# Splitting the last normalisation and the output store into two token halves, with the token-half staging buffers and semaphores reworked

A Trainium2 kernel in raw Bass, reviewed for correctness before it was run.

## The reference

~~~python
import jax, jax.numpy as jnp
from jax import lax
import numpy as np
D_MODEL = 1024
BATCH = 1
SEQ = 256
DEPTH = 2
HEAD_DIM = 64
BLOCK = 128
SWA_Q_HEADS = 8
SWA_KV_HEADS = 2
SWA_GROUP = SWA_Q_HEADS // SWA_KV_HEADS
SWA_WINDOW = 128
SB_HEADS = 8
ROPE_THETA = 10000.0
SWA_WIDTH = SWA_Q_HEADS * HEAD_DIM
SWA_KV_WIDTH = SWA_KV_HEADS * HEAD_DIM
SB_WIDTH = SB_HEADS * HEAD_DIM
N_BRANCHES = 2
OFF_K_SWA = SWA_WIDTH
OFF_V_SWA = OFF_K_SWA + SWA_KV_WIDTH
OFF_Q_SB = OFF_V_SWA + SWA_KV_WIDTH
OFF_K_SB = OFF_Q_SB + SB_WIDTH
OFF_V_SB = OFF_K_SB + SB_WIDTH
OFF_GATE_SWA = OFF_V_SB + SB_WIDTH
OFF_GATE_SB = OFF_GATE_SWA + D_MODEL
IN_COLS = OFF_GATE_SB + D_MODEL
IN_SPLITS = (OFF_K_SWA, OFF_V_SWA, OFF_Q_SB, OFF_K_SB, OFF_V_SB, OFF_GATE_SWA, OFF_GATE_SB)
PEER_HEADS = 8
PEER_NKEYS = 128
PEER_EXPERTS = PEER_NKEYS * PEER_NKEYS
PEER_TOPK = 16
PEER_QDIM = 256
PEER_HALF = PEER_QDIM // 2
PEER_CHUNK = 128
N_MOD = 6
NORM_EPS = 1e-6
NEG_INF = -1e30
kernel_name = "hybrid_swa_stickbreak_peer_adaln"
def rms_norm(x, g):
    x32 = x.astype(jnp.float32)
    y = x32 * lax.rsqrt(jnp.mean(x32 * x32, axis=-1, keepdims=True) + NORM_EPS)
    return (y * g.astype(jnp.float32)).astype(x.dtype)
def apply_rope(x, positions):
    dh = x.shape[-1]
    half = dh // 2
    inv_freq = jnp.power(ROPE_THETA, -jnp.arange(half, dtype=jnp.float32) * (2.0 / dh))
    ang = positions.astype(jnp.float32)[..., None] * inv_freq
    cos = jnp.cos(ang)[:, :, None, :]
    sin = jnp.sin(ang)[:, :, None, :]
    x32 = x.astype(jnp.float32)
    x1, x2 = x32[..., :half], x32[..., half:]
    return jnp.concatenate([x1 * cos - x2 * sin, x2 * cos + x1 * sin], axis=-1).astype(x.dtype)
def sliding_window_attention(q, k, v, sinks):
    B, S = q.shape[0], q.shape[1]
    nb = S // BLOCK
    qb = q.reshape(B, nb, BLOCK, SWA_KV_HEADS, SWA_GROUP, HEAD_DIM)
    def banded(t):
        tb = t.reshape(B, nb, BLOCK, SWA_KV_HEADS, HEAD_DIM)
        prev = jnp.pad(tb, ((0, 0), (1, 0), (0, 0), (0, 0), (0, 0)))[:, :-1]
        return jnp.concatenate([prev, tb], axis=2)
    kw, vw = banded(k), banded(v)
    scores = jnp.einsum('bnqhgd,bnkhd->bnhgqk', qb, kw).astype(jnp.float32) * (HEAD_DIM ** -0.5)
    qi = jnp.arange(BLOCK)[:, None] + BLOCK
    kj = jnp.arange(2 * BLOCK)[None, :]
    diff = qi - kj
    in_window = (diff >= 0) & (diff < SWA_WINDOW)
    key_abs = jnp.arange(nb)[:, None] * BLOCK - BLOCK + kj
    valid = in_window[None] & (key_abs >= 0)[:, None, :]
    scores = jnp.where(valid[None, :, None, None], scores, NEG_INF)
    sink = jnp.broadcast_to(
        sinks.astype(jnp.float32).reshape(1, 1, SWA_KV_HEADS, SWA_GROUP, 1, 1),
        scores.shape[:-1] + (1,))
    probs = jax.nn.softmax(jnp.concatenate([scores, sink], axis=-1), axis=-1)[..., :-1]
    out = jnp.einsum('bnhgqk,bnkhd->bnqhgd', probs.astype(v.dtype), vw)
    return out.reshape(B, S, SWA_WIDTH)
def stick_breaking_attention(q, k, v):
    B, S = q.shape[0], q.shape[1]
    nb = S // BLOCK
    qb = q.reshape(B, nb, BLOCK, SB_HEADS, HEAD_DIM).transpose(1, 0, 3, 2, 4)
    kt = k.transpose(0, 2, 1, 3)
    vt = v.transpose(0, 2, 1, 3)
    kpos = jnp.arange(S)
    def one_block(args):
        q_blk, blk = args
        z = jnp.einsum('bhqd,bhkd->bhqk', q_blk, kt).astype(jnp.float32) * (HEAD_DIM ** -0.5)
        qpos = blk * BLOCK + jnp.arange(BLOCK)
        strict = kpos[None, :] < qpos[:, None]
        log_1m = jnp.where(strict, jax.nn.log_sigmoid(-z), 0.0)
        between = lax.cumsum(log_1m, axis=3, reverse=True) - log_1m
        attn = jnp.where(strict, jnp.exp(jax.nn.log_sigmoid(z) + between), 0.0)
        return jnp.einsum('bhqk,bhkd->bhqd', attn.astype(vt.dtype), vt)
    out = lax.map(one_block, (qb, jnp.arange(nb)))
    return out.transpose(1, 0, 3, 2, 4).reshape(B, S, SB_WIDTH)
def peer_ffn(h, w_q, sub_keys, u, v):
    B, S, D = h.shape
    q = (h @ w_q).reshape(B, S, PEER_HEADS, 2, PEER_HALF)
    sk = jnp.einsum('bshpd,hpnd->bshpn', q, sub_keys).astype(jnp.float32)
    top_s, top_i = lax.top_k(sk, PEER_TOPK)
    n_cand = PEER_TOPK * PEER_TOPK
    cand_s = (top_s[..., 0, :, None] + top_s[..., 1, None, :]).reshape(B, S, PEER_HEADS, n_cand)
    cand_i = (top_i[..., 0, :, None] * PEER_NKEYS + top_i[..., 1, None, :]).reshape(B, S, PEER_HEADS, n_cand)
    best_s, best_pos = lax.top_k(cand_s, PEER_TOPK)
    expert_idx = jnp.take_along_axis(cand_i, best_pos, axis=-1)
    gates = jax.nn.softmax(best_s, axis=-1)
    n_sel = PEER_HEADS * PEER_TOPK
    nc = (B * S) // PEER_CHUNK
    h_c = h.reshape(nc, PEER_CHUNK, D)
    idx_c = expert_idx.reshape(nc, PEER_CHUNK, n_sel)
    g_c = gates.astype(h.dtype).reshape(nc, PEER_CHUNK, n_sel)
    def chunk(args):
        hc, ic, gc = args
        act = jax.nn.gelu(jnp.einsum('tkd,td->tk', jnp.take(u, ic, axis=0), hc), approximate=False)
        return jnp.einsum('tk,tkd->td', gc * act, jnp.take(v, ic, axis=0))
    return lax.map(chunk, (h_c, idx_c, g_c)).reshape(B, S, D)
def setup_inputs(seed: int = 0) -> dict:
    key = jax.random.key(seed)
    ks = jax.random.split(key, 20)
    f32 = jnp.float32
    d = D_MODEL
    x = jax.random.normal(ks[0], (BATCH, SEQ, d), f32)
    c = jax.random.normal(ks[1], (BATCH, d), f32)
    offsets = jax.random.randint(ks[2], (BATCH, 1), 0, 512, dtype=jnp.int32)
    positions = (offsets + jnp.arange(SEQ, dtype=jnp.int32)[None, :]).astype(jnp.int32)
    ada_w = jax.random.normal(ks[3], (DEPTH, d, N_MOD * d), f32) * d ** -0.5
    ada_b = jax.random.normal(ks[4], (DEPTH, N_MOD * d), f32) * 0.02
    norm1_g = 1.0 + 0.02 * jax.random.normal(ks[5], (DEPTH, d), f32)
    w_in = jax.random.normal(ks[6], (DEPTH, d, IN_COLS), f32) * d ** -0.5
    swa_sinks = jax.random.normal(ks[7], (DEPTH, SWA_Q_HEADS), f32) * 0.5
    w_branch_swa = jax.random.normal(ks[8], (DEPTH, SWA_WIDTH, d), f32) * SWA_WIDTH ** -0.5
    w_branch_sb = jax.random.normal(ks[9], (DEPTH, SB_WIDTH, d), f32) * SB_WIDTH ** -0.5
    w_out = jax.random.normal(ks[10], (DEPTH, d, d), f32) * d ** -0.5
    norm2_g = 1.0 + 0.02 * jax.random.normal(ks[11], (DEPTH, d), f32)
    peer_wq = jax.random.normal(ks[12], (DEPTH, d, PEER_HEADS * PEER_QDIM), f32) * d ** -0.5
    peer_subkeys = jax.random.normal(ks[13], (DEPTH, PEER_HEADS, 2, PEER_NKEYS, PEER_HALF), f32) * PEER_HALF ** -0.5
    peer_u = jax.random.normal(ks[14], (DEPTH, PEER_EXPERTS, d), f32) * d ** -0.5
    peer_v = jax.random.normal(ks[15], (DEPTH, PEER_EXPERTS, d), f32) * PEER_HEADS ** -0.5
    final_g = 1.0 + 0.02 * jax.random.normal(ks[16], (d,), f32)
    return {"x": x, "c": c, "positions": positions, "ada_w": ada_w, "ada_b": ada_b,
            "norm1_g": norm1_g, "w_in": w_in, "swa_sinks": swa_sinks,
            "w_branch_swa": w_branch_swa, "w_branch_sb": w_branch_sb, "w_out": w_out,
            "norm2_g": norm2_g, "peer_wq": peer_wq, "peer_subkeys": peer_subkeys,
            "peer_u": peer_u, "peer_v": peer_v, "final_g": final_g}
def reference(x, c, positions, ada_w, ada_b, norm1_g, w_in, swa_sinks, w_branch_swa, w_branch_sb,
              w_out, norm2_g, peer_wq, peer_subkeys, peer_u, peer_v, final_g):
    B, S = x.shape[0], x.shape[1]
    c_act = jax.nn.silu(c)
    for l in range(DEPTH):
        mod = c_act @ ada_w[l] + ada_b[l]
        shift1, scale1, gate1, shift2, scale2, gate2 = [m[:, None, :] for m in jnp.split(mod, N_MOD, axis=-1)]
        h = rms_norm(x, norm1_g[l]) * (1.0 + scale1) + shift1
        proj = h @ w_in[l]
        q_a, k_a, v_a, q_b, k_b, v_b, g_a, g_b = jnp.split(proj, IN_SPLITS, axis=-1)
        q_a = apply_rope(q_a.reshape(B, S, SWA_Q_HEADS, HEAD_DIM), positions)
        k_a = apply_rope(k_a.reshape(B, S, SWA_KV_HEADS, HEAD_DIM), positions)
        y_a = sliding_window_attention(q_a, k_a, v_a.reshape(B, S, SWA_KV_HEADS, HEAD_DIM), swa_sinks[l])
        y_b = stick_breaking_attention(q_b.reshape(B, S, SB_HEADS, HEAD_DIM),
                                       k_b.reshape(B, S, SB_HEADS, HEAD_DIM),
                                       v_b.reshape(B, S, SB_HEADS, HEAD_DIM))
        merged = (jax.nn.sigmoid(g_a) * (y_a @ w_branch_swa[l])
                  + jax.nn.sigmoid(g_b) * (y_b @ w_branch_sb[l]))
        x = x + gate1 * (merged @ w_out[l])
        h2 = rms_norm(x, norm2_g[l]) * (1.0 + scale2) + shift2
        x = x + gate2 * peer_ffn(h2, peer_wq[l], peer_subkeys[l], peer_u[l], peer_v[l])
    return rms_norm(x, final_g)
_drawn_inputs = setup_inputs
def setup_inputs(seed=0):
    import zlib
    import numpy as np
    out = dict(_drawn_inputs(seed))
    spreads = {}
    factors = {'swa_sinks': 5.8, 'final_g': 2.815}
    for name, (base, spread) in spreads.items():
        noise = np.random.default_rng([zlib.crc32(name.encode()), seed]).standard_normal(out[name].shape)
        drawn = base * np.exp(spread * noise) if base else spread * noise
        out[name] = __import__('jax').numpy.asarray(drawn.astype(out[name].dtype))
    for name, factor in factors.items():
        out[name] = (out[name] * factor).astype(out[name].dtype)
    return out
~~~

## The kernel before

This version passed the check below.

Parts that the change does not touch are left out, as marked.

~~~python
from contextlib import ExitStack
import numpy as np
import concourse.bass as bass
from concourse import mybir
F32 = mybir.dt.float32
F32R = mybir.dt.float32r
BF16 = mybir.dt.bfloat16
I32 = mybir.dt.int32
U32 = mybir.dt.uint32
ACT = mybir.ActivationFunctionType
ALU = mybir.AluOpType
AX = mybir.AxisListType
P = 128
D = 1024
KD = D // P
T = 256
TT = T // P
HD = 64
CH = KD * P
RAW = 4
W = 4
AHEAD = 3
POOL_LOW = 2
N_QA, N_V, N_PAD, N_QB, N_G, N_BR, N_OUT, N_WQ = 5, 5, 2, 8, 16, 8, 8, 16
SPLITS = N_QA + N_V + N_PAD + N_QB + N_G + N_BR + N_OUT + N_WQ
N_ADA, N_ADA1 = 48, 16
N_ADA2 = N_ADA - N_ADA1
ADA_HEADS = N_QA + N_PAD
ADA_STEPS = tuple(range(24))
ADA_BR = (1, 3, 5)
ADA_OUT = ADA_HEADS + len(ADA_STEPS) + len(ADA_BR)
ADA_WQ = (0, 0, 4, 5, 10, 11)
TOPK_WQ = ((1, 0, 0), (2, 0, 1), (3, 0, 2), (3, 0, 3), (6, 1, 0), (7, 1, 1), (8, 1, 2), (9, 1, 3),
           (12, 2, 0), (12, 2, 1), (13, 2, 2), (13, 2, 3))
LOOK = 3
EXP_WQ = 6
SA = 4
AP = 2
AB = SA // AP
M_QA = 0
M_V = M_QA + N_QA
M_PAD = M_V + N_V
M_QB = M_PAD + N_PAD
M_G = M_QB + N_QB
M_BR = M_G + N_G
M_OUT = M_BR + N_BR
M_WQ = M_OUT + N_OUT
assert ADA_OUT + N_OUT + len(ADA_WQ) == N_ADA
assert N_QA == N_V and SPLITS % RAW == 0 and M_G % W == 0
E_QA = 0
E_V = E_QA + N_QA
E_QB = E_V + N_V
E_WQ = E_QB + N_QB + N_G
E_SK = E_WQ + N_WQ
EVACS = E_SK
assert EVACS % 2 == 0
HALF = 64
PAIRS = 8
SWA = 4
BLOCKS = ((0, P), (P, 384))
UNITS = 16
PICKS = 16
SLOTS = UNITS * PICKS
RING = 14
LATE = 6
RING_BIG = RING - LATE
DIAGS = 8
GROUP = 4
ROW = 2 * D
EXPERTS = 128 * 128
SHORT = [(n, n + 2) for n in range(SLOTS - PICKS, SLOTS - 2, 2)] + [(SLOTS - 2, SLOTS - 1), (SLOTS - 1, SLOTS)]
GROUP_OF = [(n, n + GROUP) for n in range(0, SLOTS - PICKS, GROUP)] + SHORT
GROUPS = len(GROUP_OF)
EARLY = SLOTS // TT + 16
C_ID, C_TRI, C_ROT = 0, 128, 256
C_SWB = 384
C_SBB = C_SWB + 384
C_ONE = C_SBB + 384
C_IOTA = C_ONE + P
C_MISC = C_IOTA + 128
NCONST = C_MISC + 4
B_QK = 0
B_VT = B_QK + 13 * T
B_GT = B_VT + TT * 640
B_Y = B_GT + 16 * T
B_MG = B_Y + KD * T
B_AT = B_MG + KD * T
RU = 8
B_SQ = B_GT
B_ADA0 = B_SQ + 8 * T
B_H = B_Y
HB = HALF * T
B_QP = RING_BIG * ROW
QP = 4
B_SKV = B_QP + QP * T
B_Q = B_SKV + 16 * 256
B_SUB = 2 * HB - 16 * P
B_RMS = B_SUB - T
B_ADA = B_RMS - SA * CH
K_CUT, K_VAL, K_CAND, K_CCUT, K_REC, K_BEST8, K_POS = 0, 128, 160, 416, 672, 736, 752
K_BEST = 768
K_RECS = K_BEST + 256
K_PRES = K_RECS + 64
K_EXP = K_PRES + 32
K_SUM = K_EXP + 256
Q_DIAG = B_Q
Q_IDX = Q_DIAG + DIAGS * P
Q_DOT = Q_IDX + SLOTS
Q_ACT = Q_DOT + SLOTS
Q_NEG = Q_ACT + SLOTS
B_TK = Q_NEG + UNITS
B_CACT = max(B_AT + RU * 4 * 384, B_TK + K_SUM + 32)
B_SMALL = B_CACT + D
assert B_SMALL + 184 <= B_ADA
assert B_MG + 14 * CH <= B_CACT and B_ADA0 + 2 * CH <= B_Y and B_CACT + D <= B_ADA and 2 * CH == ROW
B_YT0 = B_QP
B_YT1 = 0
B_SQT = B_QP
NEG = -1e30
LOWEST = -3.0e38
TWO_PI_1 = 6.28125
TWO_PI_2 = float(np.float32(2 * np.pi - TWO_PI_1) // 2 ** -19 * 2 ** -19)
TWO_PI_3 = float(2 * np.pi - TWO_PI_1 - TWO_PI_2)
PI_DOWN = 3.1415925
ROUND = 12582912.0
def constants():
    c = np.zeros((P, NCONST), np.float32)
    a = np.arange(P)
    c[:, C_ID:C_ID + P] = np.eye(P)
    c[:, C_TRI:C_TRI + P] = a[:, None] >= a[None, :]
    for d in range(P):
        lo = d % HD < HD // 2
        c[d + HD // 2 if lo else d - HD // 2, C_ROT + d] = -1.0 if lo else 1.0
    q, k = a[:, None], a[None, :]
    c[:, C_SWB:C_SWB + P] = np.where(k <= q, 0.0, NEG)
# ... lines 136 to 148 left out
def build(nc, depth, consts, stream, ada, ada_pairs, subkeys, params, xT, cB, pos, final_g, pairs, outT):
    with ExitStack() as ctx:
        def sb(name, shape, dt=F32):
            return ctx.enter_context(nc.sbuf_tensor(name, shape, dt))
        def sem(name):
            return ctx.enter_context(nc.semaphore(name))
        big = sb("big", [P, 2 * HB])
        raw = sb("raw", [P, RAW, CH])
        with nc.sbuf_tensor("wsp", [P, W, 2, CH], F32R) as wsp, nc.sbuf_tensor("hs", [P, 2, KD * T], F32R) as hs:
# ... lines 158 to 165 left out
        acc = ctx.enter_context(nc.psum_tensor("acc", [P, 2, 512], F32))
        pg = ctx.enter_context(nc.psum_tensor("pg", [P, 2, 512], F32))
        yac = ctx.enter_context(nc.psum_tensor("yac", [P, 4, 512], F32))
# ... lines 169 to 179 left out
        ada_free = sem("ada_free")
        hi_done = sem("hi_done")
        split_done = sem("split_done")
        chunk_done = sem("chunk_done")
        acc_free = sem("acc_free")
        pg_free = sem("pg_free")
        cact_ready = sem("cact_ready")
        angle_done = sem("angle_done")
        rope_table = sem("rope_table")
        mod_ready = sem("mod_ready")
        sq_done = sem("sq_done")
        ssq_done = sem("ssq_done")
        rms_done = sem("rms_done")
        xn_done = sem("xn_done")
        src_hi = sem("src_hi")
        src_done = sem("src_done")
        rot_done = sem("rot_done")
        rope_done = sem("rope_done")
        sc_done = sem("sc_done")
        d1_done = sem("d1_done")
        a1_done = sem("a1_done")
        d2_done = sem("d2_done")
        b_done = sem("b_done")
        d3_done = sem("d3_done")
        a2_done = sem("a2_done")
# ... lines 205 to 211 left out
        row_in = [sem(f"row_in{r}") for r in range(RING)]
        h2tok_done = sem("h2tok_done")
        dot_done = sem("dot_done")
        gelu_done = sem("gelu_done")
        weight_done = sem("weight_done")
        diag_done = sem("diag_done")
        slot_done = sem("slot_done")
        gexp_done = sem("gexp_done")
        y0tok_taken = sem("y0tok_taken")
        y0T_done = sem("y0T_done")
        x0_taken = sem("x0_taken")
        sq0_done = sem("sq0_done")
        ytok_taken = sem("ytok_taken")
        yT_done = sem("yT_done")
        x1_taken = sem("x1_taken")
        sq1_done = sem("sq1_done")
        out_stored = sem("out_stored")
        dve_step = sem("dve_step")
        act_step = sem("act_step")
        def col(base, n=1):
            return big[:, base:base + n]
        st = col(B_SMALL, 96).rearrange("p (n c) -> p n c", c=24)
        mod = col(B_SMALL + 96, 48)
        modn = col(B_SMALL + 144, N_ADA1)
        gs = col(B_SMALL + 160, 2 * KD)
# ... lines 237 to 272 left out
        class Steps:
            def __init__(self, eng, s):
                self.eng, self.s, self.n = eng, s, 0
            def mark(self, ins):
                self.n += 1
                ins.then_inc(self.s, 1)
            def join(self):
                self.eng.wait_ge(self.s, self.n)
            def link(self, ins):
                self.mark(ins)
                self.join()
# ... lines 284 to 301 left out
        def act_high(act, L, m, i=0):
# ... lines 303 to 305 left out
            nc.scalar.activation(split(m, 0, 0, n), raw[:, m % RAW, 0:n],
                                 ACT.Copy).then_inc(hi_done, 1)
        def dve_low(dve, L, m, i=0):
            dve.wait_ge(hi_done, nth(L, SPLITS, m + 1, i, 4))
# ... lines 310 to 317 left out
        TERMS = ((0, 1), (1, 0), (0, 0))
# ... lines 319 to 329 left out
        def _(sp):
            sp.dma_start(cosT[:, :].bitcast(I32), pos).then_inc(con_in, 16)
            sp.dma_start(con[:, :], consts).then_inc(con_in, 16)
            sp.dma_start(cact, cB).then_inc(c_in, 16)
            def load(n, L, i, per):
                src = stream[nth(L, SPLITS, n, i, per), :, :]
                sp.dma_start(raw[:, n % RAW, :], src).then_inc(landed[n % RAW], 16)
            def load_next(L, n, i=0, per=4):
                sp.wait_ge(split_done, nth(L, SPLITS, n - RAW + 1, i, per))
                load(n, L, i, per)
            def load_first(k):
                for a in (k, KD + k):
                    sp.dma_start(ada_first(a), ada[a, :, :]).then_inc(first_ada_in[k], 16)
            load_first(0)
            load_first(1)
            sp.dma_start(x[:, :], xT).then_inc(x_in, 16)
            sp.dma_start(par[:, :], params[0, :, :]).then_inc(params_in, 16)
            load_first(2)
            load_first(3)
# ... lines 349 to 355 left out
            load(3, 0, 0, 0)
            sp.dma_start(fg[:, :], final_g).then_inc(gain_in, 16)
            sp.dma_start(col(B_SUB, 2 * CH), subkeys[0, :, :]).then_inc(subkeys_in, 16)
            for L in range(depth):
                for n in range(RAW, SPLITS):
                    load_next(L, n)
                    if L and n == M_QB:
                        sp.dma_start(col(B_SUB, 2 * CH), subkeys[L, :, :]).then_inc(subkeys_in, 16)
                if L + 1 < depth:
                    load_next(L, SPLITS)
                    load_next(L, SPLITS + 1)
                    sp.wait_ge(topk_done, (L + 1) * UNITS)
                    sp.dma_start(par[:, :], params[L + 1, :, :]).then_inc(params_in, 16)
                    rows_landed(sp, L, SLOTS - 1)
                    load_next(L, SPLITS + 2)
                    load_next(L, SPLITS + 3)
            sp.wait_ge(xn_done, (2 * depth + 1) * KD)
            sp.dma_start(outT, col(B_H, KD * T)).then_inc(out_stored, 16)
            sp.wait_ge(out_stored, 16)
        @block.tensor
        def _(pe):
            pe.sem_inc(chunk_done, W)
            def ssq(norm):
                for k in range(KD):
                    pe.wait_ge(sq_done, norm // 2 * KD + k + 1)
                    mm = pe.matmul(yac[:, 1, 0:T], ones, col(B_SQ + k * T, T),
                                   start=(k == 0), stop=(k == KD - 1))
                mm.then_inc(ssq_done, 1)
            def ssq_half(L, t):
                for k in range(KD):
                    if t == 0 and k == 0:
                        pe.wait_ge(sq0_done, L + 1)
                    elif t == 1 and k % 4 == 0:
                        pe.wait_ge(sq1_done, 2 * L + k // 4 + 1)
                    mm = pe.matmul(yac[:, 1, t * P:(t + 1) * P], ones, col(B_SQT + k * P, P),
                                   start=(k == 0), stop=(k == KD - 1))
                if t == 1:
                    mm.then_inc(ssq_done, 1)
            def turn(L, t, source):
                for k in range(KD):
                    if t == 0 and k == 0:
                        pe.wait_ge(y0tok_taken, L + 1)
                    elif t == 1 and k % 4 == 0:
                        pe.wait_ge(ytok_taken, 2 * L + 2)
                    mm = pe.transpose(pg[:, k // 4, k % 4 * P:(k % 4 + 1) * P], col(source + k * P, P), ident)
                    if t == 1 and k % 4 == 3:
                        mm.then_inc(yT_done, 1)
                if t == 0:
                    mm.then_inc(y0T_done, 1)
            def by_features(L, m, e, i=0, source=None):
                pe.wait_ge(acc_free, nth(L, EVACS, e + 1, i, 4))
                chunk_split(pe, L, m, i)
                product(pe, acc[:, e % 2, 0:T], m, L=L, source=source).then_inc(chunk_done, 1)
            def first_two(L, m, e, source):
                outs = [acc[:, (e + c) % 2, 0:T] for c in range(2)]
                for c in range(2):
# ... lines 412 to 419 left out
                for c in range(2):
                    for k in range(KD):
                        if c == 0:
                            pe.wait_ge(src_done, nth(L, 4 * KD, source * KD + k + 1))
                        mm = pe.matmul(outs[c], split(m + c, 0, k * P, (k + 1) * P), hs[:, 1, k * T:(k + 1) * T],
                                       start=False, stop=(k == KD - 1))
                    mm.then_inc(chunk_done, 1)
            def rotate(L, n):
                c = n if n < 4 else 12
# ... lines 429 to 432 left out
            def v_transposed(L, c):
                pe.wait_ge(acc_free, nth(L, EVACS, E_V + c + 3))
                for t in range(TT):
                    mm = pe.transpose(yac[:, 1 + c // 2, c % 2 * T + t * P:c % 2 * T + (t + 1) * P],
                                      att(c, 1)[:, t * P:(t + 1) * P], ident)
                mm.then_inc(vT_done, 1)
            def pair_scores(L, p):
                if p == 0:
# ... lines 441 to 445 left out
                for lo, hi in ((0, P), (P, 384)) if p < SWA else ((0, T), (T, 384)):
                    for a in range(2):
# ... lines 448 to 454 left out
                        mm = pe.matmul(pg[:, a, lo:hi], rows, cols, start=True, stop=True)
                mm.then_inc(sc_done, 1)
            def pair_middle(L, p):
                pe.wait_ge(d2_done, nth(L, PAIRS, p + 1))
# ... lines 459 to 464 left out
                for a in range(2):
# ... lines 466 to 469 left out
                    else:
# ... lines 471 to 473 left out
                        mm = pe.matmul(out[:, T:384], tri, c[:, T:384], start=True, stop=True, skip_group_check=True)
                mm.then_inc(b_done, 1)
            def pair_values(L, p):
                pe.wait_ge(a2_done, nth(L, PAIRS, p + 1))
                if p >= 2:
                    pe.wait_ge(y_taken, nth(L, PAIRS, p - 1))
                for t in range(TT):
                    for a in range(2):
# ... lines 482 to 484 left out
                        mm = pe.matmul(out, vtok(t)[:, vc:vc + HD], w, start=(t == 0), stop=(t == 1),
                                       skip_group_check=True)
                mm.then_inc(av_done, 1)
            def h2_by_tokens(t):
                out = pg if t == 0 else acc
                for k in range(KD):
                    for b in range(2):
                        mm = pe.matmul(out[:, k // 4, k % 4 * P:(k % 4 + 1) * P],
                                       hs[:, b, k * T + t * P:k * T + (t + 1) * P].bitcast(F32), ident,
                                       start=(k % 4 == 0 and b == 0), stop=(k % 4 == 3 and b == 1),
                                       skip_group_check=True)
                mm.then_inc(h2tok_done, 1)
            def head_subkeys(L, h):
                if h == 0:
                    pe.wait_ge(subkeys_in, nth(L, 16, 16))
                pe.wait_ge(acc_free, nth(L, EVACS, E_WQ + 2 * h + 1 + 3))
                if h >= 2:
                    pe.wait_ge(sk_taken, nth(L, 8, h - 1))
                out = yac[:, 2 + h % 2, :]
                for t in range(TT):
                    for p in range(2):
                        mm = pe.matmul(out[:, (2 * t + p) * P:(2 * t + p + 1) * P],
                                       col(B_QP + (2 * h + p) % QP * T + t * P, P),
                                       col(B_SUB + (2 * h + p) * P, P), start=True, stop=True)
                mm.then_inc(sk_done, 1)
            def add_pick(L, n):
                t = n // (SLOTS // TT)
                pe.wait_ge(diag_done, nth(L, SLOTS, n + 1))
                for w in range(2):
                    mm = pe.matmul(yac[:, 2 * t + w, :], diag(n), row(n)[:, D + w * 512:D + (w + 1) * 512],
                                   start=(n % (SLOTS // TT) == 0), stop=(n % (SLOTS // TT) == SLOTS // TT - 1))
                mm.then_inc(slot_done, 1)
            pe.wait_ge(con_in, 32)
            for L in range(depth):
                if L == 0:
                    ssq(1)
                first_two(L, M_QA, E_QA, 0)
                for c in range(2, N_QA):
                    by_features(L, M_QA + c, E_QA + c)
                for c in range(N_V):
                    by_features(L, M_V + c, E_V + c)
                    rotate(L, c)
                for m in range(M_PAD, M_QB):
                    chunk_split(pe, L, m)
                    pe.matmul(yac[:, 2, 0:2], split(m, 0, 0, P), split(m, 1, 0, 2),
                              start=True, stop=True).then_inc(chunk_done, 1)
                for c in range(N_V):
# ... lines 532 to 547 left out
                for i in range(N_OUT // 4):
                    for c in range(4):
                        chunk_split(pe, L, M_OUT + c, i)
                        pe.wait_ge(pg_free, nth(L, N_BR + N_OUT, N_BR + c + 1, i, 4))
                        product(pe, pg[:, c % 2, 0:T], M_OUT + c, L=L,
                                source=None if c else 2).then_inc(chunk_done, 1)
                ssq(nth(L, 2, 2))
                first_two(L, M_WQ, E_WQ, 3)
# ... lines 556 to 565 left out
                for n in range(SLOTS):
# ... lines 567 to 569 left out
                    if n == EARLY + 24:
                        ssq_half(L, 0)
                turn(L, 1, B_YT1)
                ssq_half(L, 1)
        @block.scalar
        def _(act):
            a = Steps(act, act_step)
            act.sem_inc(acc_free, 2)
            nc_act = nc.scalar
            def squares(k0, k1):
                for k in range(k0, k1):
                    nc_act.activation(col(B_SQ + k * T, T), x[:, k * T:(k + 1) * T], ACT.Square).then_inc(sq_done, 1)
            def root(norm):
                if norm % 2 == 0 or norm == 1:
                    act.preload_act_table(ACT.Sqrt)
                act.wait_ge(ssq_done, norm)
                nc_act.activation(rms, yac[:, 1, 0:T], ACT.Sqrt, bias=eps, scale=1.0 / D).then_inc(rms_done, 1)
            def modulated(L, w):
                for k in range(KD):
                    act.wait_ge(xn_done, nth(L, 2 * KD, w * KD + k + 1))
                    nc_act.activation(hs[:, 0, k * T:(k + 1) * T], col(B_H + k * T, T), ACT.Identity,
                                      bias=mod[:, 24 * w + k:24 * w + k + 1]).then_inc(src_hi, 1)
            def out_square(L, c):
                act.wait_ge(pg_free, nth(L, N_BR + N_OUT, 2 + N_BR + c + 1))
                squares(c, c + 1)
            def store(L, m, e, dst, i=0):
                chunk_used(act, L, m, i)
                nc_act.activation(dst, acc[:, e % 2, 0:T], ACT.Copy).then_inc(acc_free, 1)
            def pair_a1(L, p):
                act.wait_ge(d1_done, nth(L, PAIRS, p + 1))
                s = st[:, p % 4, :]
                if p < SWA:
# ... lines 602 to 606 left out
                    for w in range(2):
                        ins = nc_act.activation(s[:, 12 + w:16:2], s[:, 4 + w:8:2], ACT.Exp,
                                                bias=sinks[:, p + SWA * w:p + SWA * w + 1])
                    ins.then_inc(a1_done, 1)
                else:
                    a.link(nc_act.activation(pair(p, 1), pair(p, 0), ACT.Abs))
                    a.link(nc_act.activation(pair(p, 2), pair(p, 1), ACT.Exp, scale=-1.0))
                    nc_act.activation(pair(p, 1), pair(p, 2), ACT.Ln, bias=one).then_inc(a1_done, 1)
            def pair_a2(L, p):
                if p < SWA:
                    act.wait_ge(b_done, nth(L, PAIRS, p + 1))
                    nc_act.activation(pair(p, 2), yac[:, 0:2, 0:384], ACT.Copy).then_inc(a2_done, 1)
                else:
                    act.wait_ge(d3_done, nth(L, PAIRS - SWA, p - SWA + 1))
                    nc_act.activation(pair(p, 2), pair(p, 3), ACT.Exp).then_inc(a2_done, 1)
            def store_subkeys(L, h):
                act.wait_ge(sk_done, nth(L, 8, h + 1))
                both = col(B_SKV, 16 * 256).rearrange("p (t c) -> p t c", t=TT)[:, :, h * 256:(h + 1) * 256]
                nc_act.activation(both, yac[:, 2 + h % 2, :].rearrange("p (t c) -> p t c", t=TT),
                                  ACT.Copy).then_inc(sk_taken, 1)
            def pick_exp(L, u):
                act.wait_ge(topk_done, nth(L, UNITS, u + 1))
                nc_act.activation(top(K_EXP + 16 * u, 16), top(K_BEST + 16 * u, 16), ACT.Exp,
                                  bias=col(Q_NEG + u), accum_out=top(K_SUM + u, 1)).then_inc(gexp_done, 1)
                act.preload_act_table(ACT.Gelu)
            def pick_gelu(L, g):
# ... lines 633 to 636 left out
            def pick_diag(L, g):
                act.wait_ge(weight_done, nth(L, GROUPS, g + 1))
                for n in range(*GROUP_OF[g]):
                    if n >= DIAGS:
                        act.wait_ge(slot_done, nth(L, SLOTS, n - DIAGS + 1))
                    nc_act.activation(diag(n), ident, ACT.Copy, scale=col(Q_ACT + n)).then_inc(diag_done, 1)
            act.wait_ge(c_in, 16)
            nc_act.activation(cact, cact, ACT.Silu).then_inc(cact_ready, 1)
            act.wait_ge(angle_done, 1)
            nc_act.activation(sinT[:, :], qk(0), ACT.Sin)
            nc_act.activation(cosT[:, :], qk(1), ACT.Sin).then_inc(rope_table, 1)
            for L in range(depth):
                if L == 0:
# ... lines 650 to 679 left out
                for k in range(KD):
# ... lines 681 to 683 left out
                    nc_act.activation(hs[:, 0, k * T:(k + 1) * T], col(B_Y + k * T, T),
                                      ACT.Copy).then_inc(src_hi, 1)
                a.clear()
                act.preload_act_table(ACT.Sigmoid)
                act.wait_ge(acc_free, nth(L, EVACS, E_WQ + 2))
                for i in range(N_BR // 4):
                    for c in range(4):
                        both = col(B_GT, 16 * T).rearrange("p (b c t) -> p b c t", b=2, t=T)[
                            :, :, bass.ds(nth(i, 4, c), 1), :].rearrange("p b c t -> p b (c t)")
                        nc_act.activation(both, both, ACT.Sigmoid).then_inc(sig_done, 1)
                        act_high(act, L, M_BR + c + AHEAD, i)
                chunk_used(act, L, M_BR + N_BR - 1)
                for k in range(KD):
                    act.wait_ge(pg_free, nth(L, N_BR + N_OUT, 2 + k + 1))
                    nc_act.activation(hs[:, 0, k * T:(k + 1) * T], col(B_MG + k * T, T),
                                      ACT.Copy).then_inc(src_hi, 1)
                for c in range(N_OUT):
                    act_high(act, L, M_OUT + c + AHEAD)
# ... lines 702 to 718 left out
                for g in range(GROUPS):
                    pick_gelu(L, g)
                    pick_diag(L, g)
                    if g == EARLY // GROUP - 2:
                        act.wait_ge(slot_done, nth(L, SLOTS, SLOTS // TT))
                        nc_act.activation(col(B_YT0, D), yac[:, 0:2, :], ACT.Copy).then_inc(y0tok_taken, 1)
                    if g == EARLY // GROUP + 4:
                        act.wait_ge(x0_taken, L + 1)
                        nc_act.activation(col(B_SQT, KD * P).rearrange("p (k t) -> p k t", t=P),
                                          token_half(x[:, :], 0), ACT.Square).then_inc(sq0_done, 1)
                    if L + 1 < depth and GROUP_OF[g][1] == SLOTS - 6:
                        act.wait_ge(slot_done, nth(L, SLOTS, SLOTS - 8))
                        act_high(act, L + 1, 0)
                        act_high(act, L + 1, 1)
                    if g % 4 == 0 and g // 4 + 1 < UNITS:
                        pick_exp(L, g // 4 + 1)
                act.preload_act_table(ACT.Sqrt)
                act.wait_ge(slot_done, nth(L, SLOTS, SLOTS))
                nc_act.activation(col(B_YT1, D // 2), yac[:, 2, :], ACT.Copy).then_inc(ytok_taken, 1)
                for w in range(2):
                    act.wait_ge(x1_taken, 2 * L + w + 1)
                    nc_act.activation(col(B_SQT + w * 4 * P, 4 * P).rearrange("p (k t) -> p k t", t=P),
                                      token_half(x[:, :], 1, 4 * w, 4 * w + 4), ACT.Square).then_inc(sq1_done, 1)
                a.clear()
            root(2 * depth + 1)
        @block.vector
        def _(dve):
            v = nc.vector
            d = Steps(dve, dve_step)
            dve.sem_inc(pg_free, 2)
            def inverse(norm):
                dve.wait_ge(rms_done, norm)
                d.link(v.reciprocal(rms, rms))
            def normalised(norm, gain, low=None):
                if norm > 1:
                    inverse(norm)
                else:
                    dve.wait_ge(mod_ready, 1)
                for k in range(KD):
                    v.scalar_tensor_tensor(col(B_H + k * T, T), x[:, k * T:(k + 1) * T], gain[:, k:k + 1], rms,
                                           ALU.mult, ALU.mult).then_inc(xn_done, 1)
                if low:
                    for k in range(KD):
                        low(k)
            def source(L, s, w):
                def low(k):
                    dve.wait_ge(src_hi, nth(L, 4 * KD, s * KD + k + 1))
                    v.scalar_tensor_tensor(hs[:, 1, k * T:(k + 1) * T], col(B_H + k * T, T),
                                           mod[:, 24 * w + k:24 * w + k + 1],
                                           hs[:, 0, k * T:(k + 1) * T].bitcast(F32),
# ... lines 769 to 791 left out
            def pair_d1(L, p):
                dve.wait_ge(sc_done, nth(L, PAIRS, p + 1))
                z, s = pg[:, :, 0:384], st[:, p % 4, :]
                if p < SWA:
# ... lines 796 to 800 left out
                    v.scalar_tensor_tensor(s[:, 4:8].rearrange("p (b a) -> p b a", a=2),
                                           s[:, 0:4].rearrange("p (b a) -> p b a", a=2), -1.0,
                                           nsinks[:, 2 * p:2 * p + 2].unsqueeze(1).to_broadcast([P, 2, 2]),
                                           ALU.mult, ALU.min).then_inc(d1_done, 1)
                else:
                    v.scalar_tensor_tensor(pair(p, 0), z, HD ** -0.5, both(con[:, C_SBB:C_SBB + 384]),
                                           ALU.mult, ALU.add).then_inc(d1_done, 1)
            def pair_d2(L, p):
                dve.wait_ge(a1_done, nth(L, PAIRS, p + 1))
                s = st[:, p % 4, :]
                if p < SWA:
                    d.link(v.tensor_tensor(s[:, 16:20], s[:, 8:12], s[:, 12:16], ALU.add))
                    d.link(v.reciprocal(s[:, 20:24], s[:, 16:20]))
                    for b, (lo, hi) in enumerate(BLOCKS):
                        w = pair(p, 1)[:, :, lo:hi]
                        ins = v.tensor_tensor(w, w, s[:, 20 + 2 * b:22 + 2 * b].unsqueeze(2).to_broadcast(
                            [P, 2, hi - lo]), ALU.mult)
                    ins.then_inc(d2_done, 1)
                else:
                    v.scalar_tensor_tensor(pair(p, 3), pair(p, 0), 0.0, pair(p, 1), ALU.max,
                                           ALU.add).then_inc(d2_done, 1)
            def pair_d3(L, p):
                dve.wait_ge(b_done, nth(L, PAIRS, p + 1))
                v.tensor_tensor(pair(p, 3), pair(p, 0), yac[:, 0:2, 0:384], ALU.subtract).then_inc(d3_done, 1)
            def pair_out(L, p):
                dve.wait_ge(av_done, nth(L, PAIRS, p + 1))
                v.tensor_copy(col(B_Y + p * T, T), yac[:, 2 + p % 2, 0:T]).then_inc(y_taken, 1)
            def top16(values, cut, best, index):
                d.link(v.max(best[:, 0:8], values))
# ... lines 830 to 846 left out
            def topk_record(L, i):
# ... lines 848 to 852 left out
                d.mark(v.tensor_copy(rec, top(K_REC, 64).bitcast(U32)))
                v.tensor_scalar(col(Q_NEG + i), top(K_BEST8, 1), -1.0, None, ALU.mult).then_inc(topk_done, 1)
                d.join()
                eqs = [top(K_CAND, 256).rearrange("p (r a) -> p r a", a=16),
# ... lines 857 to 878 left out
            def next_mods(L):
                dve.wait_ge(params_in, nth(L, 16, 16))
                d.link(v.tensor_tensor(mod[:, 0:N_ADA1], modn[:, :], par[:, 0:N_ADA1], ALU.add))
                v.scalar_tensor_tensor(gs[:, 0:KD], mod[:, 8:16], 1.0, par[:, 48:56],
                                       ALU.add, ALU.mult).then_inc(mod_ready, 1)
            def add_half(t, k):
                xc = x[:, k * T + t * P:k * T + (t + 1) * P]
                return v.scalar_tensor_tensor(xc, pg[:, k // 4, k % 4 * P:(k % 4 + 1) * P],
                                              mod[:, 40 + k:41 + k], xc, ALU.mult, ALU.add)
            def pick_dots(L, g):
                for n in range(*GROUP_OF[g]):
                    t = n // (SLOTS // TT)
                    if n % (SLOTS // TT) == 0:
                        dve.wait_ge(h2tok_done, nth(L, TT, t + 1))
                    rows_landed(dve, L, n)
                    h2 = (pg if t == 0 else acc)[:, :, :].rearrange("p w c -> p (w c)")
                    ins = v.tensor_tensor_reduce(row(n)[:, 0:D], row(n)[:, 0:D], h2, 1.0, 0.0, ALU.mult, ALU.add,
                                                 col(Q_DOT + n))
                ins.then_inc(dot_done, 1)
            def unit_gates(L, u):
                dve.wait_ge(gexp_done, nth(L, UNITS, u + 1))
# ... lines 900 to 902 left out
            def pick_weights(L, g):
                dve.wait_ge(gelu_done, nth(L, GROUPS, g + 1))
                n, end = GROUP_OF[g]
                a = col(Q_ACT + n, end - n)
                v.tensor_tensor(a, a, top(K_EXP + n, end - n), ALU.mult).then_inc(weight_done, 1)
            dve.wait_ge(con_in, 32)
            ang, cang, turns = qk(0), qk(1), qk(2)
# ... lines 910 to 933 left out
            for L in range(depth):
# ... lines 935 to 948 left out
                for c in (0, 2, 4):
# ... lines 950 to 952 left out
                    for a in range(n):
                        ins = v.tensor_copy(dst[:, :, (c + a) * P:(c + a + 1) * P],
                                            yac[:, 1 + c // 2, a * T:(a + 1) * T].rearrange("p (t f) -> p t f", t=TT))
                    ins.then_inc(vtok_ready, 1)
                v.tensor_scalar(nsinks[:, :].rearrange("p (q a) -> p q a", a=2),
                                sinks.rearrange("p (a q) -> p q a", a=2), -1.0, None, ALU.mult)
# ... lines 959 to 992 left out
                for c in range(N_OUT):
# ... lines 994 to 997 left out
                    v.scalar_tensor_tensor(xc, pg[:, c % 2, 0:T], mod[:, 16 + c:17 + c],
                                           xc, ALU.mult, ALU.add).then_inc(pg_free, 1)
                source(L, 3, 1)
                for c in range(N_WQ):
# ... lines 1002 to 1014 left out
                for u in range(UNITS):
                    unit_gates(L, u)
                    for q, g in enumerate(g for g in range(GROUPS) if GROUP_OF[g][0] // PICKS == u):
                        pick_dots(L, g)
                        if u + LOOK < UNITS:
                            if q == 0 and u + LOOK < 8:
                                scores_in(L, u + LOOK)
                            topk_part(L, u + LOOK, q)
                        pick_weights(L, g)
                        if g == EARLY // GROUP + 2:
                            dve.wait_ge(y0T_done, L + 1)
                            for k in range(KD):
                                ins = add_half(0, k)
                            ins.then_inc(x0_taken, 1)
                        if L + 1 < depth:
                            if GROUP_OF[g] == SHORT[0]:
                                next_mods(L + 1)
                            if GROUP_OF[g][1] == SLOTS - 4:
                                dve_low(dve, L + 1, 0)
                                dve_low(dve, L + 1, 1)
                    d.clear()
                dve.wait_ge(slot_done, nth(L, SLOTS, SLOTS))
                v.tensor_copy(col(B_YT1 + D // 2, D // 2), yac[:, 3, :]).then_inc(ytok_taken, 1)
                for w in range(2):
                    dve.wait_ge(yT_done, nth(L, 2, w + 1))
                    for k in range(4 * w, 4 * w + 4):
                        ins = add_half(1, k)
                    ins.then_inc(x1_taken, 1)
                d.clear()
            dve.wait_ge(gain_in, 16)
            normalised(2 * depth + 1, fg)
        @block.gpsimd
        def _(pool):
            g = nc.gpsimd
            for L in range(depth):
                def load_ada(a):
                    n = L * N_ADA + a
                    if n >= SA:
                        pool.wait_ge(ada_free, n - SA + AP)
                    pool.dma_start(adab(a % SA, AP * CH), ada_pairs[n // AP, :, :]).then_inc(
                        ada_in[a // AP % AB], 16)
                if L == 0:
                    pool.wait_ge(first_ada_in[KD - 1], 32)
                for a in range(0, ada_columns(L), AP):
                    load_ada(a)
                def gather(n):
                    if RING_BIG <= n < RING_BIG + W:
                        pool.wait_ge(chunk_done, (L + 1) * SPLITS + n - RING_BIG + 1)
                    if n == RING_BIG + W:
                        pool.wait_ge(h2tok_done, L * TT + TT)
                    if n >= RING:
                        pool.wait_ge(slot_done, L * SLOTS + n - RING + 1)
                    g.indirect_dma_start(row(n), None, pairs,
                                         bass.IndirectOffsetOnAxis(ap=col(Q_IDX + n).bitcast(U32), axis=0)).then_inc(
                        row_in[n % RING], 16)
                for n in range(SLOTS):
# ... lines 1071 to 1077 left out
def kernel(x, c, positions, ada_w, ada_b, norm1_g, w_in, swa_sinks, w_branch_swa, w_branch_sb,
# ... lines 1079 to 1111 left out
    arrays = {
# ... lines 1113 to 1115 left out
        "ada_pairs": np.ascontiguousarray(
            ada[N_ADA1:].reshape(-1, AP, P, CH).transpose(0, 2, 1, 3).reshape(-1, P, AP * CH)),
        "subkeys": sub,
        "params": params,
        "xT": np.ascontiguousarray(x[0].reshape(T, KD, P).transpose(2, 1, 0).reshape(P, KD * T)),
        "cB": np.ascontiguousarray(np.broadcast_to(c[0], (P, D))),
        "pos": np.ascontiguousarray(np.broadcast_to(positions, (P, T))).astype(np.int32),
        "final_g": np.ascontiguousarray(arr(final_g).reshape(KD, P).T),
        "pairs": pairs,
    }
    nc = bacc.Bacc("TRN2", target_bir_lowering=False, num_devices=1)
    aps = [nc.dram_tensor(k, v.shape, mybir.dt.from_np(v.dtype), kind="ExternalInput").ap()
           for k, v in arrays.items()]
    out = nc.dram_tensor("outT", (P, KD * T), F32, kind="ExternalOutput").ap()
    build(nc, depth, *aps, out)
    got = run(nc, [arrays], core_ids=[0]).results[0]["outT"]
    return got.reshape(P, KD, T).transpose(2, 1, 0).reshape(1, T, D)
~~~

## The change

The change takes work off the tail of each layer. The sum of squares of the first 128 tokens is already known while the second half's experts are still being gathered. Its root and reciprocal therefore move into the group loop, and in the last layer those tokens are normalised, scaled and stored early from `B_SQT`. The second half's expert sum is evacuated one bank at a time, with `half_done` and two `ytok_taken` semaphores, into a staging area moved to `B_SKV`. The output tensor becomes `(TT, P, KD * P)`, so each half is stored as contiguous pieces.

~~~diff
--- before.py
+++ after.py
@@ -113,9 +113,9 @@
 B_SMALL = B_CACT + D
 assert B_SMALL + 184 <= B_ADA
 assert B_MG + 14 * CH <= B_CACT and B_ADA0 + 2 * CH <= B_Y and B_CACT + D <= B_ADA and 2 * CH == ROW
 B_YT0 = B_QP
-B_YT1 = 0
+B_YT1 = B_SKV
 B_SQT = B_QP
 NEG = -1e30
 LOWEST = -3.0e38
 TWO_PI_1 = 6.28125
@@ -188,8 +188,12 @@
         rope_table = sem("rope_table")
         mod_ready = sem("mod_ready")
         sq_done = sem("sq_done")
         ssq_done = sem("ssq_done")
+        ssq0_done = sem("ssq0_done")
+        rms0_done = sem("rms0_done")
+        out0_done = sem("out0_done")
+        half_done = sem("half_done")
         rms_done = sem("rms_done")
         xn_done = sem("xn_done")
         src_hi = sem("src_hi")
         src_done = sem("src_done")
@@ -220,9 +224,9 @@
         y0tok_taken = sem("y0tok_taken")
         y0T_done = sem("y0T_done")
         x0_taken = sem("x0_taken")
         sq0_done = sem("sq0_done")
-        ytok_taken = sem("ytok_taken")
+        ytok_taken = [sem(f"ytok_taken{w}") for w in range(2)]
         yT_done = sem("yT_done")
         x1_taken = sem("x1_taken")
         sq1_done = sem("sq1_done")
         out_stored = sem("out_stored")
@@ -368,11 +372,15 @@
                     sp.dma_start(par[:, :], params[L + 1, :, :]).then_inc(params_in, 16)
                     rows_landed(sp, L, SLOTS - 1)
                     load_next(L, SPLITS + 2)
                     load_next(L, SPLITS + 3)
-            sp.wait_ge(xn_done, (2 * depth + 1) * KD)
-            sp.dma_start(outT, col(B_H, KD * T)).then_inc(out_stored, 16)
-            sp.wait_ge(out_stored, 16)
+            sp.wait_ge(out0_done, 1)
+            sp.dma_start(outT[0, :, :], col(B_SQT, KD * P)).then_inc(out_stored, 16)
+            for w in range(2):
+                sp.wait_ge(xn_done, 2 * depth * KD + 4 * w + 4)
+                sp.dma_start(outT[1, :, w * 4 * P:(w + 1) * 4 * P], col(B_H + w * 4 * P, 4 * P)).then_inc(
+                    out_stored, 16)
+            sp.wait_ge(out_stored, 48)
         @block.tensor
         def _(pe):
             pe.sem_inc(chunk_done, W)
             def ssq(norm):
@@ -388,16 +396,15 @@
                     elif t == 1 and k % 4 == 0:
                         pe.wait_ge(sq1_done, 2 * L + k // 4 + 1)
                     mm = pe.matmul(yac[:, 1, t * P:(t + 1) * P], ones, col(B_SQT + k * P, P),
                                    start=(k == 0), stop=(k == KD - 1))
-                if t == 1:
-                    mm.then_inc(ssq_done, 1)
+                mm.then_inc(ssq_done if t == 1 else ssq0_done, 1)
             def turn(L, t, source):
                 for k in range(KD):
                     if t == 0 and k == 0:
                         pe.wait_ge(y0tok_taken, L + 1)
                     elif t == 1 and k % 4 == 0:
-                        pe.wait_ge(ytok_taken, 2 * L + 2)
+                        pe.wait_ge(ytok_taken[k // 4], L + 1)
                     mm = pe.transpose(pg[:, k // 4, k % 4 * P:(k % 4 + 1) * P], col(source + k * P, P), ident)
                     if t == 1 and k % 4 == 3:
                         mm.then_inc(yT_done, 1)
                 if t == 0:
@@ -512,8 +519,10 @@
                 pe.wait_ge(diag_done, nth(L, SLOTS, n + 1))
                 for w in range(2):
                     mm = pe.matmul(yac[:, 2 * t + w, :], diag(n), row(n)[:, D + w * 512:D + (w + 1) * 512],
                                    start=(n % (SLOTS // TT) == 0), stop=(n % (SLOTS // TT) == SLOTS // TT - 1))
+                    if n == SLOTS - 1 and w == 0:
+                        mm.then_inc(half_done, 1)
                 mm.then_inc(slot_done, 1)
             pe.wait_ge(con_in, 32)
             for L in range(depth):
                 if L == 0:
@@ -582,9 +591,11 @@
             def root(norm):
                 if norm % 2 == 0 or norm == 1:
                     act.preload_act_table(ACT.Sqrt)
                 act.wait_ge(ssq_done, norm)
-                nc_act.activation(rms, yac[:, 1, 0:T], ACT.Sqrt, bias=eps, scale=1.0 / D).then_inc(rms_done, 1)
+                t0 = 0 if norm % 2 == 0 or norm == 1 else P
+                nc_act.activation(rms[:, t0:T], yac[:, 1, t0:T], ACT.Sqrt, bias=eps,
+                                  scale=1.0 / D).then_inc(rms_done, 1)
             def modulated(L, w):
                 for k in range(KD):
                     act.wait_ge(xn_done, nth(L, 2 * KD, w * KD + k + 1))
                     nc_act.activation(hs[:, 0, k * T:(k + 1) * T], col(B_H + k * T, T), ACT.Identity,
@@ -729,13 +740,18 @@
                     if L + 1 < depth and GROUP_OF[g][1] == SLOTS - 6:
                         act.wait_ge(slot_done, nth(L, SLOTS, SLOTS - 8))
                         act_high(act, L + 1, 0)
                         act_high(act, L + 1, 1)
+                    if g == EARLY // GROUP + 8:
+                        act.preload_act_table(ACT.Sqrt)
+                        act.wait_ge(ssq0_done, L + 1)
+                        nc_act.activation(rms[:, 0:P], yac[:, 1, 0:P], ACT.Sqrt, bias=eps,
+                                          scale=1.0 / D).then_inc(rms0_done, 1)
                     if g % 4 == 0 and g // 4 + 1 < UNITS:
                         pick_exp(L, g // 4 + 1)
                 act.preload_act_table(ACT.Sqrt)
-                act.wait_ge(slot_done, nth(L, SLOTS, SLOTS))
-                nc_act.activation(col(B_YT1, D // 2), yac[:, 2, :], ACT.Copy).then_inc(ytok_taken, 1)
+                act.wait_ge(half_done, L + 1)
+                nc_act.activation(col(B_YT1, D // 2), yac[:, 2, :], ACT.Copy).then_inc(ytok_taken[0], 1)
                 for w in range(2):
                     act.wait_ge(x1_taken, 2 * L + w + 1)
                     nc_act.activation(col(B_SQT + w * 4 * P, 4 * P).rearrange("p (k t) -> p k t", t=P),
                                       token_half(x[:, :], 1, 4 * w, 4 * w + 4), ACT.Square).then_inc(sq1_done, 1)
@@ -747,9 +763,16 @@
             d = Steps(dve, dve_step)
             dve.sem_inc(pg_free, 2)
             def inverse(norm):
                 dve.wait_ge(rms_done, norm)
-                d.link(v.reciprocal(rms, rms))
+                r = rms if norm % 2 == 0 or norm == 1 else rms[:, P:T]
+                d.link(v.reciprocal(r, r))
+            def final_half(t, dst, signal):
+                for k in range(KD):
+                    ins = v.scalar_tensor_tensor(col(dst + k * P, P), x[:, k * T + t * P:k * T + (t + 1) * P],
+                                                 fg[:, k:k + 1], rms[:, t * P:(t + 1) * P], ALU.mult, ALU.mult)
+                    if t == 1 or k == KD - 1:
+                        ins.then_inc(signal, 1)
             def normalised(norm, gain, low=None):
                 if norm > 1:
                     inverse(norm)
                 else:
@@ -1025,25 +1048,31 @@
                             dve.wait_ge(y0T_done, L + 1)
                             for k in range(KD):
                                 ins = add_half(0, k)
                             ins.then_inc(x0_taken, 1)
+                        if g == EARLY // GROUP + 10:
+                            dve.wait_ge(rms0_done, L + 1)
+                            d.link(v.reciprocal(rms[:, 0:P], rms[:, 0:P]))
+                            if L + 1 == depth:
+                                dve.wait_ge(gain_in, 16)
+                                final_half(0, B_SQT, out0_done)
                         if L + 1 < depth:
                             if GROUP_OF[g] == SHORT[0]:
                                 next_mods(L + 1)
                             if GROUP_OF[g][1] == SLOTS - 4:
                                 dve_low(dve, L + 1, 0)
                                 dve_low(dve, L + 1, 1)
                     d.clear()
                 dve.wait_ge(slot_done, nth(L, SLOTS, SLOTS))
-                v.tensor_copy(col(B_YT1 + D // 2, D // 2), yac[:, 3, :]).then_inc(ytok_taken, 1)
+                v.tensor_copy(col(B_YT1 + D // 2, D // 2), yac[:, 3, :]).then_inc(ytok_taken[1], 1)
                 for w in range(2):
                     dve.wait_ge(yT_done, nth(L, 2, w + 1))
                     for k in range(4 * w, 4 * w + 4):
                         ins = add_half(1, k)
                     ins.then_inc(x1_taken, 1)
                 d.clear()
-            dve.wait_ge(gain_in, 16)
-            normalised(2 * depth + 1, fg)
+            inverse(2 * depth + 1)
+            final_half(1, B_H, xn_done)
         @block.gpsimd
         def _(pool):
             g = nc.gpsimd
             for L in range(depth):
@@ -1125,8 +1154,8 @@
     }
     nc = bacc.Bacc("TRN2", target_bir_lowering=False, num_devices=1)
     aps = [nc.dram_tensor(k, v.shape, mybir.dt.from_np(v.dtype), kind="ExternalInput").ap()
            for k, v in arrays.items()]
-    out = nc.dram_tensor("outT", (P, KD * T), F32, kind="ExternalOutput").ap()
+    out = nc.dram_tensor("outT", (TT, P, KD * P), F32, kind="ExternalOutput").ap()
     build(nc, depth, *aps, out)
     got = run(nc, [arrays], core_ids=[0]).results[0]["outT"]
-    return got.reshape(P, KD, T).transpose(2, 1, 0).reshape(1, T, D)
+    return got.reshape(TT, P, KD, P).transpose(0, 3, 2, 1).reshape(1, T, D)
~~~

## The check

The check is the build for the chip, then a run in the instruction-level simulator with its race detector on. The run must end, and the outputs must be finite and agree with the reference within bounds. The ways it can end:

A. it passes
B. a data race: two accesses to the same memory (SBUF, PSUM or DRAM) that nothing orders, a PSUM bank conflict among them
C. a semaphore race: a wait that different increments can meet, or an increment or clear that is not ordered with a wait and can change what the wait sees
D. deadlock or hang: instructions wait on each other for ever, whether the build finds the cycle, the simulator stops, or the run times out
E. NaN or inf turns up in an output or on the way
F. wrong values: finite, but they differ from the reference by more than the check allows
G. a read of memory that was never written or still holds another tile's data, or an access out of bounds
H. the build refuses the kernel: no space, an operand or instruction that the hardware rules do not allow, or a check of the builder such as low-precision accumulation
I. the chip stops the program with an error

## The review, before the run

**Addresses.** `B_QP` = 16384, so `B_SQT` and `B_YT0` cover columns 16384–17407. `B_SKV` = 17408, so the new `B_YT1` covers 17408–18431. `B_H` covers 8704–10751, `B_RMS` 30464–30719. `EARLY` = 144, so the new ACT root runs at g = 44 (picks 176–179) and the new DVE step at g = 46.

**Least trusted: `B_SQT` in the last layer.**
- DVE writes it with `final_half(0, B_SQT, out0_done)`. That write is safe: PE's reads in `ssq_half(L, 0)` reach DVE through `ssq0_done` and `rms0_done`.
- SP then issues `sp.dma_start(outT[0, :, :], col(B_SQT, KD * P))`, which reads all 1024 columns and signals only `out_stored`.
- Later ACT writes the same columns with `col(B_SQT + w * 4 * P, 4 * P)` as the destination of Square, for w = 0 and 1. This runs in every layer, including the last.
- ACT's only wait there is `x1_taken`, which comes from DVE. DVE reaches it through `slot_done` and `yT_done`, never through the store.
- The only wait on `out_stored` is SP's `wait_ge(out_stored, 48)` at the very end.
- So the DMA read and ACT's overwrite have no ordering path. The 68 or so picks between them make the store likely to finish first in time, and values would probably be right, but no semaphore says so. A detector that follows ordering reports a write over a buffer whose read is still open.
- Before the change the only output store read `B_H`, and nothing wrote `B_H` afterwards.

**Checked and found safe.**
- `B_YT1` over the subkey scores: top-k work ends at u = 12 on DVE. ACT's write follows later `weight_done` waits, and DVE's own half follows its full `slot_done` wait.
- `half_done` instead of `slot_done`: only the w = 1 matmul of pick 255 may still run. It writes `yac` bank 3 and reads ring row 255 % 14 = 3 (6144–8191). ACT reads bank 2 and writes 17408 onward. Later ACT work waits on `x1_taken`, after DVE's full `slot_done` wait.
- `ytok_taken[k // 4]` at L + 1: one increment per layer each, matching columns 0–511 from ACT and 512–1023 from DVE.
- `pg` reuse in `turn(L, 1)`: ACT passed `x0_taken` at g = 40 before giving `ytok_taken[0]`, so the first half's reads are over.
- `yac[:, 1, 0:P]` read at g = 44: `ssq0_done` covers it, and PE is then writing banks 2 and 3. `ssq_half(L, 1)` comes after ACT's `sq1_done`.
- `rms`: odd norms above 1 touch only `P:T` in both `root` and `inverse`. The `0:P` half has its own root and linked reciprocal. Norm 1 and the even norms keep full width.
- `x` on DVE: `add_half` to `final_half` is ordered through `x0_taken`, ACT, PE and `rms0_done`. The second half goes through `x1_taken`, `sq1_done`, `ssq_done` and `rms_done`.
- Deadlock: PE does `ssq_half(L, 0)` after pick 168, needing `sq0_done` from g = 40. ACT has issued diagonals through 179 before waiting at g = 44. DVE's wait at g = 46 follows a gelu that ACT issues after that root.
- Counts: `xn_done` reaches 2·depth·8 + 4 and + 8. `out_stored` is three DMAs of 16, which is 48.
- `B_H` at the end: DVE has waited for all slots, so ring rows 4 and 5 are free.
- Layout: `(t, p, k, tok)` transposed by `(0, 3, 2, 1)` gives token, then feature k·128 + p. This is correct.
- Activation tables: the Sqrt preload at g = 44 is followed by `pick_exp`, which preloads Gelu again.

Chances: A 12, B 78, C 3, D 2, E 1, F 2, G 1, H 1, I 0.

Forecast: B

## The result

The version failed with a data race.

~~~text
RaceCondition: Single-core race (core 0)
WRITE(big) without proper synchronization with prior op READ(big) that updates out_stored to 16, but this WRITE only waited on out_stored >= 0. The prior op is SDMA packets on HWDGE queue of SP (qSPDynamicHW) engines 0,1,2,3,4,5,6,7,8,9,10,11,12,13,14,15 (#161 on engine 0).
Prior Instruction I-348 :  SP DMACopy wait:S[out0_done]>=1 out=[dt.float32@outT_set:[[1024, 128], [1, 1024]]] in=[dt.float32@big_set+16384:[[32768, 128], [1, 1024]]] queue=qSPDynamicHW mode=Copy oob_is_err=True cce_op=AluOpType.bypass single_packet=False ant_dge_precooked=True  update:S[out_stored]+=16
Current Instruction I-8650 : ACT Activation wait:S[x1_taken]>=3 out=[dt.float32@big_set+16384:[[32768, 128], [1, 512]]] in=[dt.float32@x_set+128:[[2048, 128], [256, 4], [1, 128]], 0, 1, 0] func=ActivationFunctionType.Square  update:S[sq1_done]++1
~~~

## The repair

A later version passed the same check. Against the failing version:

~~~diff
--- before.py
+++ after.py
@@ -109,18 +109,19 @@
 Q_ACT = Q_DOT + SLOTS
 Q_NEG = Q_ACT + SLOTS
 B_TK = Q_NEG + UNITS
 B_CACT = max(B_AT + RU * 4 * 384, B_TK + K_SUM + 32)
 B_SMALL = B_CACT + D
 assert B_SMALL + 184 <= B_ADA
 assert B_MG + 14 * CH <= B_CACT and B_ADA0 + 2 * CH <= B_Y and B_CACT + D <= B_ADA and 2 * CH == ROW
 B_YT0 = B_QP
 B_YT1 = B_SKV
+B_OUT0 = B_SKV + D
 B_SQT = B_QP
 NEG = -1e30
 LOWEST = -3.0e38
 TWO_PI_1 = 6.28125
 TWO_PI_2 = float(np.float32(2 * np.pi - TWO_PI_1) // 2 ** -19 * 2 ** -19)
 TWO_PI_3 = float(2 * np.pi - TWO_PI_1 - TWO_PI_2)
 PI_DOWN = 3.1415925
 ROUND = 12582912.0
 def constants():
@@ -368,19 +369,19 @@
                 if L + 1 < depth:
                     load_next(L, SPLITS)
                     load_next(L, SPLITS + 1)
                     sp.wait_ge(topk_done, (L + 1) * UNITS)
                     sp.dma_start(par[:, :], params[L + 1, :, :]).then_inc(params_in, 16)
                     rows_landed(sp, L, SLOTS - 1)
                     load_next(L, SPLITS + 2)
                     load_next(L, SPLITS + 3)
             sp.wait_ge(out0_done, 1)
-            sp.dma_start(outT[0, :, :], col(B_SQT, KD * P)).then_inc(out_stored, 16)
+            sp.dma_start(outT[0, :, :], col(B_OUT0, KD * P)).then_inc(out_stored, 16)
             for w in range(2):
                 sp.wait_ge(xn_done, 2 * depth * KD + 4 * w + 4)
                 sp.dma_start(outT[1, :, w * 4 * P:(w + 1) * 4 * P], col(B_H + w * 4 * P, 4 * P)).then_inc(
                     out_stored, 16)
             sp.wait_ge(out_stored, 48)
         @block.tensor
         def _(pe):
             pe.sem_inc(chunk_done, W)
             def ssq(norm):
@@ -1048,19 +1049,19 @@
                             dve.wait_ge(y0T_done, L + 1)
                             for k in range(KD):
                                 ins = add_half(0, k)
                             ins.then_inc(x0_taken, 1)
                         if g == EARLY // GROUP + 10:
                             dve.wait_ge(rms0_done, L + 1)
                             d.link(v.reciprocal(rms[:, 0:P], rms[:, 0:P]))
                             if L + 1 == depth:
                                 dve.wait_ge(gain_in, 16)
-                                final_half(0, B_SQT, out0_done)
+                                final_half(0, B_OUT0, out0_done)
                         if L + 1 < depth:
                             if GROUP_OF[g] == SHORT[0]:
                                 next_mods(L + 1)
                             if GROUP_OF[g][1] == SLOTS - 4:
                                 dve_low(dve, L + 1, 0)
                                 dve_low(dve, L + 1, 1)
                     d.clear()
                 dve.wait_ge(slot_done, nth(L, SLOTS, SLOTS))
                 v.tensor_copy(col(B_YT1 + D // 2, D // 2), yac[:, 3, :]).then_inc(ytok_taken[1], 1)
~~~

## Which parts matter

Each of these was run through the same check:

- only the part of the repair at lines 118 to 118 (from `B_SQT = B_QP`) of the failing version: failed with a data race, as before
- the repair without its part at lines 377 to 377 (from `sp.dma_start(outT[0, :, :], col(B_SQT, KD * P)).then_inc(out_stored, 1`) of the failing version: failed with a data race, as before
- the repair without its part at lines 1057 to 1057 (from `final_half(0, B_SQT, out0_done)`) of the failing version: gave wrong values ("output 0 (1, 256, 1024): relative error 7.805e-01 (under 2e-2 is asked for); farthest at (0, 97, 671): -0.4822959899902344 for 14.985830307006836")

## Why

**The fault.** In the last layer two uses of `B_SQT` clash. It stages the first half's finished output, and afterwards it is the scratch for the second half's squares.

`B_SQT = B_QP` is 8 · 2048 = 16384, the offset `big_set+16384` in both instructions of the message. The order of events at layer index 1 (the wait `x1_taken >= 3` is 2·L + w + 1 with L = 1, w = 0):

1. At g = 46, DVE runs `final_half(0, B_SQT, out0_done)` and fills columns 16384–17407.
2. SP passes `sp.wait_ge(out0_done, 1)` and starts `sp.dma_start(outT[0, :, :], col(B_SQT, KD * P)).then_inc(out_stored, 16)`. This reads all 1024 columns and announces its end only on `out_stored`.
3. After the group loop, ACT passes `act.wait_ge(x1_taken, 2 * L + w + 1)` and writes Square results to `col(B_SQT + w * 4 * P, 4 * P)`. For w = 0 that is columns 16384–16895, the `[1, 512]` in the message.

`x1_taken` comes from DVE, which waits for slots and transposes and never for the store. The only wait on `out_stored` is SP's own, `sp.wait_ge(out_stored, 48)`. ACT therefore "only waited on out_stored >= 0". The start of the store is ordered against DVE; its end is ordered against nothing that ACT does. The w = 1 Square has the same gap for columns 16896–17407, but the run stopped at the first.

Before the change the only output store read `B_H` at the very end, so no store was open while ACT wrote squares.

**The repair.** It adds `B_OUT0 = B_SKV + D`, columns 18432–19455, and moves both the producer and the store there. ACT's squares then touch nothing that an open store reads. This is a cure: the conflict is gone, not hidden.

The range is disjoint from `B_YT1` (17408–18431). By the layout in `store_subkeys`, each token half takes 2048 columns, so both buffers lie in the first half's subkey scores (17408–19455). Lines left out hide when those scores are last read. The passing run supports their being finished by g = 46.

**What the part runs decide.**
- The constant alone changes nothing, since nothing uses it: the race stays.
- Without the store's part, the store still reads `B_SQT` and still races. The stored data would also be the wrong buffer.
- Without the DVE part, no race is reported. The store then sends whatever lay in `B_OUT0`, and values are wrong at token 97, which is in the first half. This run also shows that DVE's write into `B_SQT` is itself ordered against PE's earlier reads and ACT's later writes. The store's open read was the only offender.

So the store's line removes the race, and the DVE line keeps the values right with it.

Another cure would be a wait `out_stored >= 16` on ACT before the second half's squares in the last layer (not before the first half's, on which the store itself depends). SP issues the second and third stores only after `xn_done` counts that depend on those squares, so 16 could only mean the first store. It would make ACT wait for a DMA (not run).

**Not settled.** Nothing shows whether the store had in fact finished before the Square in simulated time, nor what the failing version would have output.

## On a chip

It could do harm: engines synchronise only through semaphores (the Trainium skill, "Trainium Architecture — The Big Picture"), and the store announces its end only on `out_stored`, for which ACT does not wait. A store still reading when ACT writes could send squares of the second half as output for the first 128 tokens. By the code about 68 picks lie between the two, so it may rarely or never strike. No chip run is shown.

## The review in hindsight

The review was right, and named both instructions that the tool later reported. The deciding step was to list every later writer of `B_SQT` after the new store and then look for any wait that carries the store's end: "The only wait on `out_stored` is SP's `wait_ge(out_stored, 48)` at the very end." It also did not let the time gap count as ordering, which is where a reader could have passed the change.

Its claim that DVE's write into `B_SQT` was safe is borne out by the run without the DVE part, which got past the race detector with that write still in place. Its remark that values "would probably be right" remains unproven, because the check stopped at the race.

## What to carry to other kernels

When a store is moved earlier, treat its source as held until its completion semaphore is waited for on a path that the next writer follows, and look for every later writer of those columns on every engine. A wait that guards the start of a DMA says nothing about its end, and a long stretch of other work in between is not ordering. When the staging buffer is then moved, move producer and consumer together: one without the other gave a race or wrong values here.
